# A change to a kernel

A Trainium2 kernel in raw Bass. Each change is traced through the code before it is run; then its result is given, and at the end why.

## The inputs

From the reference program:

~~~python
D_MODEL = 1024
BATCH = 1
SEQ = 1024
DEPTH = 1
N_META = 16
GRID_W = 64
HEAD_DIM = 64
N_Q_HEADS = 8
N_KV_HEADS = 2
GQA_GROUP = N_Q_HEADS // N_KV_HEADS
ATTN_WIDTH = N_Q_HEADS * HEAD_DIM
KV_WIDTH = N_KV_HEADS * HEAD_DIM
FOURIER_GROUPS = 8
FOURIER_GROUP_DIM = 64
FOURIER_WIDTH = FOURIER_GROUPS * FOURIER_GROUP_DIM
MIX_WIDTH = FOURIER_WIDTH + ATTN_WIDTH
IN_WIDTH = 2 * FOURIER_WIDTH + ATTN_WIDTH + 2 * KV_WIDTH + ATTN_WIDTH
SPLIT_POINTS = (FOURIER_WIDTH, 2 * FOURIER_WIDTH, 2 * FOURIER_WIDTH + ATTN_WIDTH,
                2 * FOURIER_WIDTH + ATTN_WIDTH + KV_WIDTH,
                2 * FOURIER_WIDTH + ATTN_WIDTH + 2 * KV_WIDTH)
Q_BLOCK = 128
ROPE_THETA = 10000.0
AXIS_ROT_DIM = HEAD_DIM // 2
AXIS_N_FREQ = AXIS_ROT_DIM // 2
EPS = 1e-6
ATT_HEADS = 8
ATT_WIDTH = ATT_HEADS * HEAD_DIM
CONV_GROUPS = 8
CONV_WIDTH = D_MODEL - ATT_WIDTH
CONV_K = 3
FFN_CONV_K = 3
D_FF = 2816
RMS_EPS = 1e-6
_drawn_inputs = setup_inputs
def setup_inputs(seed=0):
    out = dict(first_inputs(seed))
    for name, value in second_inputs(seed + 1).items():
        if name != "x":
            out[name + "_2"] = value
    return out
def setup_inputs(seed=0):
    import zlib
    import numpy as np
    out = dict(_drawn_inputs(seed))
    spreads = {}
    factors = {'b_fmix': 4.271, 'q_norm_g': 8.0, 'k_norm_g': 8.0}
    for name, (base, spread) in spreads.items():
        noise = np.random.default_rng([zlib.crc32(name.encode()), seed]).standard_normal(out[name].shape)
        drawn = base * np.exp(spread * noise) if base else spread * noise
        out[name] = __import__('jax').numpy.asarray(drawn.astype(out[name].dtype))
    for name, factor in factors.items():
        out[name] = (out[name] * factor).astype(out[name].dtype)
    return out
~~~

## The kernel

This version passes the check below. Parts that the changes do not touch are left out, as marked.

~~~python
from contextlib import ExitStack
import concourse.bass as bass
import numpy as np
from concourse import mybir
F32 = mybir.dt.float32
F32R = mybir.dt.float32r
ALU = mybir.AluOpType
ACT = mybir.ActivationFunctionType
AX = mybir.AxisListType.X
P = 128
D = 1024
KT = D // P
N_TOK = 1024
TT = N_TOK // P
# ... lines 15 to 17 left out
DH = 64
HEADS = 8
KV_HEADS = 2
GROUP = HEADS // KV_HEADS
FW = 512
FOLD = POS // 2
FOLDS = 522
NF = 5
REST = {0: FOLD + 1 - 4 * P, 1: FOLD - 1 - 4 * P}
HALF = FOLD // 2
SLOT = 4 * HALF
# ... lines 29 to 31 left out
KTILES = 9
FF = 2816
FT = FF // P
PAIR = 2 * P
PAIRS = HEADS * TT // 2
NEG = -2.0 ** 100
# ... lines 38 to 40 left out
C_FIN = 0
# ... lines 42 to 49 left out
C_CONV = C_QK2 + 8
# ... lines 51 to 65 left out
U_CONV = 16
# ... lines 67 to 73 left out
def tm_signals():
    groups = [(2 * NF, C_FIN + 4)]
# ... lines 76 to 80 left out
    for units, used in groups:
        for u in range(units):
            if used is not None and u == units - 1:
                out.append(("w_used", used))
            else:
                count += 1
                out.append(("tm_mm", count))
    return out
SEMS = """
zero_set w_staged0 w_staged1 w_hi w_split w_used tm_mm tm_free fm_free nt_in0 nt_in1 nt_xn nt_mm nt_hi nt_free
v_chain a_chain rs_ss rs_y consts vec_zero vec_in vec_t vec_done rope_in cw_zero cw_in cw_mm cw_hi cw_done
fold_sum fold_hi fold_done fpad tm_hi tail_in tail_hi tail_done ch_a ch_out
gate_sig gate_out gate_stored vv_set
# ... lines 94 to 100 stand in the diff
""".split()
def two_block_kernel(nc, a, const, scratch, out):
    ctx = ExitStack()
    with ctx:
        S = {name: ctx.enter_context(nc.semaphore(name)) for name in SEMS}
        TM = tm_signals()
        base = (nc.sbuf_base + 63) // 64 * 64
        def at(name, shape, first, dt=F32):
            size = int(np.prod(shape[1:]))
            assert first + size <= TOP, (name, first + size, TOP)
            return nc.alloc_sbuf_tensor_at(name, shape, dt, offset=base + 4 * first)
# ... lines 112 to 114 left out
        c0 = 10 * SLOT
        IDENT = at("ident", [P, P], c0)
        VEC = at("vectors", [P, 3, VROWS], c0 + 128)
        SS = at("sumsq", [P, 16], c0 + 288)
        LN = at("ln", [P, 16], c0 + 304)
        YY = at("rsqrt_guess", [P, 16], c0 + 320)
        MM = at("mean", [P, 16], c0 + 336)
        YA = at("newton_a", [P, 16], c0 + 352)
        YB = at("newton_b", [P, 16], c0 + 368)
        RSTD = at("rstd", [P, 16], c0 + 384)
        RX = at("rstd_x", [P, 16], c0 + 400)
# ... lines 126 to 132 stand in the diff
        R1 = A0
        R2 = A0 + 17408
        assert TOP - R2 >= 22400 - 64, TOP - R2
        XIN, XN, GB = {}, {}, {}
# ... lines 137 to 144 left out
        AF = at("u_folded", [P, 2, KT, 2 * FOLDS - 2], R1, F32R)
        FC = at("f_in", [P, 2, 2, NF, FW], R2, F32R)
        DE = at("dft", [P, 2, 2, 4, HALF], R1, F32R)
# ... lines 148 to 173 left out
        OT = at("attended", [P, 4, PAIR], T0 + 3624)
        PT = at("probs_t", [P, 2, KTILES, 4 * P], R1, F32R)
        MIXA = at("mixed_a", [P, 2, 4, N_TOK], R1 + 9216, F32R)
        MFR = at("mixed_f_raw", [P, 4, N_TOK], R2)
        MIXF = at("mixed_f", [P, 2, 4, N_TOK], R1, F32R)
# ... lines 179 to 181 left out
        JUNK = at("junk", [P, D], R2 + 15360)
        A2 = at("h2", [P, 2, KT, N_TOK], R1, F32R)
        V2 = at("v2", [P, 2, TT, FW], R2, F32R)
        QT = at("q2_t", [P, 4, N_TOK], R2 + 8192)
# ... lines 186 to 194 stand in the diff
        ATS = at("att_split", [P, 2, 4, N_TOK], R2, F32R)
        CTS = at("conv_split", [P, 2, 4, N_TOK], R2 + 8192, F32R)
        CCB = at("cc", [P, N_TOK], R2 + 16384)
# ... lines 198 to 203 left out
        MR = at("merged_split", [P, 2, KT, N_TOK], R1, F32R)
# ... lines 205 to 210 left out
        FFT = at("ffn_mid", [P, FT, N_TOK], TOP - FT * N_TOK)
# ... lines 212 to 215 left out
        JUNK3 = at("junk3", [P, D], c1 + 12288)
        PB = ctx.enter_context(nc.psum_tensor("psum", [P, 8, 512], F32))
# ... lines 218 to 225 left out
        def plain(r):
            return r.bitcast(F32)
        def tokens_of(u):
            return (META + P * u, P) if u < TT else (0, META)
# ... lines 230 to 235 stand in the diff
        w_dram = weight_chunks(a, const)
        block = ctx.enter_context(nc.Block())
        @block.sync
        def _(sp):
            for c in range(C_UP):
# ... lines 241 to 243 left out
                for first, src in parts:
                    size = int(np.prod(src.shape[1:]))
                    dst = WS[:, c % 2, first:first + size]
                    if len(src.shape) == 3:
                        dst = dst.rearrange("p (k n) -> p k n", k=src.shape[1])
                    sp.dma_start(dst, src).then_inc(S[f"w_staged{c % 2}"], 16)
# ... lines 250 to 263 left out
        def _(pool):
            def split(c, s, r, width, staged, free):
                pool.wait_ge(S[f"w_staged{s}"], staged)
                if free is not None:
                    pool.wait_ge(S["w_used"], free)
                w = width - 8
                pool.tensor_tensor(WR[:, r, 0, w:width], WS[:, s, w:width], ZERO[:, :], ALU.add)
                pool.tensor_scalar(WR[:, r, 0, 0:w], WS[:, s, 0:w], 1.0, 0.0, ALU.mult, ALU.add).then_inc(S["w_hi"], 1)
                pool.wait_ge(S["w_hi"], c + 1)
                pool.tensor_tensor(WR[:, r, 1, 0:width], WS[:, s, 0:width], plain(WR[:, r, 0, 0:width]),
                                   ALU.subtract).then_inc(S["w_split"], 1)
# ... lines 275 to 304 left out
        def _(pe):
# ... lines 306 to 310 left out
            def three(dst, sh, sl, mh, ml, first, last):
                pe.matmul(dst, sh, mh, start=first, stop=False)
                pe.matmul(dst, sh, ml, start=False, stop=False)
                return pe.matmul(dst, sl, mh, start=False, stop=last)
# ... lines 315 to 377 left out
            for h in range(2):
                for kind in range(2):
# ... lines 380 to 382 left out
                    for ct in range(4):
                        n = T_DFT + 16 * h + 4 * kind + ct
                        pe.wait_ge(S["tm_free"], n - 3)
                        for i in range(NF):
                            sh, sl = (FC[:, x, kind, i, P * ct:P * ct + P] for x in range(2))
                            vh, vl = ((v[:, HALF * i:HALF * (i + 1)] for v in (mh, ml)) if i < 4 else
# ... lines 389 to 434 left out
            for f in range(4):
                fm_unit(U_AGATE + f, False, C_AGATE + f, a1_half).then_inc(S["w_used"], 1)
# ... lines 437 to 479 left out
            pe.wait_ge(S["o_out"], PAIRS)
            pe.wait_ge(S["o_lo"], PAIRS)
# ... lines 482 to 497 left out
            for f in range(8):
                fm_unit(U_QK2 + f, f >= 4, C_QK2 + f, a2_half).then_inc(S["w_used"], 1)
            settle(fm=U_CONV)
            def stick_scores(i):
# ... lines 502 to 553 stand in the diff
            for f in range(12):
                fm_unit(U_CONV + f, f >= 4, C_CONV + f, a2_half).then_inc(S["w_used"], 1)
            for f in range(KT):
                u, c = U_MRG + 4 * f, C_MRG + 3 * f
                fm_unit(u, True, c, a2_half).then_inc(S["w_used"], 1)
                fm_unit(u + 1, True, c + 1, a2_half).then_inc(S["w_used"], 1)
# ... lines 560 to 563 left out
                for br, m in enumerate((ATS, CTS)):
                    pe.wait_ge(S["fm_free"], u + 2 + br - 3)
# ... lines 566 to 571 left out
                ins.then_inc(S["w_used"], 1)
# ... lines 573 to 582 left out
            with pe.Fori(0, FT // 2) as i:
                for s in range(4):
                    pe.wait_ge(S["w_split"], i * 4 + (C_UP + s + 1))
                    pe.wait_ge(S["fm_free"], i * 4 + (U_UP + s - 3))
# ... lines 587 to 591 left out
                    ins.then_inc(S["w_used"], 1)
            pe.wait_ge(S["fm_free"], U_UP + 2 * FT)
            for half in range(2):
# ... lines 595 to 597 left out
                def down(j, s, first=False, last=False):
# ... lines 599 to 607 left out
                    ins.then_inc(S["w_used"], 1)
# ... lines 609 to 616 left out
        def _(act):
            chain = [0]
            jobs = [0, 0]
            def link(ins):
                chain[0] += 1
                ins.then_inc(S["a_chain"], 1)
                act.wait_ge(S["a_chain"], chain[0])
# ... lines 624 to 627 left out
            def guess(rows, col, n, scale, by_vector):
# ... lines 629 to 633 left out
                act.activation(YY[0:rows, col:col + n], LN[0:rows, col:col + n], ACT.Exp,
# ... lines 635 to 640 left out
            def load_tile(use, t, src, wait=None):
                if wait is not None:
                    act.wait_ge(S["nt_xn"], wait)
                act.dma_start(XIN[use][0:src.shape[0], (use + t) % 2, :], src).then_inc(S[f"nt_in{(use + t) % 2}"], 16)
            load_tables()
            load_tile(N_U, 0, x_rows(0))
# ... lines 647 to 653 stand in the diff
            act.wait_ge(S["vec_zero"], 1)
            nf = 2 * FT
            act.dma_start(VROW[0:nf, :, :], a["conv_ffn_w_2"][0].rearrange("i (m p) -> m i p", p=P)).then_inc(S["vec_in"], 16)
            act.dma_start(VROW[nf:nf + 4, :, :], a["conv_mix_w_2"][0].rearrange("i (m p) -> m i p", p=P)).then_inc(S["vec_in"], 16)
            act.dma_start(VROW[nf + 4:nf + 8, 0, :], a["b_fmix"][0].rearrange("(m g) d -> m (g d)", g=2)).then_inc(S["vec_in"], 16)
            act.dma_start(CWRAW[:, :, :], const["channel"]).then_inc(S["cw_in"], 16)
# ... lines 660 to 663 left out
            for t in range(KTILES + 1):
# ... lines 665 to 672 left out
                if t:
                    first, rows = tokens_of(t - 1)
                    act.wait_ge(S["nt_mm"], t)
                    act.activation(UT[:, :, first:first + rows], pair_tiles((t - 1) % 2)[:, :, 0:rows],
                                   ACT.Copy).then_inc(S["nt_free"], 1)
# ... lines 678 to 681 left out
            act.dma_start(TAILR[:, :, :], const["dft_tail"]).then_inc(S["tail_in"], 16)
            for j in range(2 * KT):
# ... lines 684 to 686 left out
                act.activation(AF[:, 0, k, FOLDS * h:FOLDS * h + n], FSUM[:, h, 0:n], ACT.Copy).then_inc(S["fold_hi"], 1)
            act.wait_ge(S["cw_mm"], 1)
            for i in range(2):
                act.activation(CW[:, 0, i, :, :], PB[:, i, :].rearrange("p (j n) -> p j n", j=4),
                               ACT.Copy).then_inc(S["cw_hi"], 1)
            act.wait_ge(S["tail_in"], 16)
            act.activation(TAIL[:, 0, :, :], TAILR[:, :, :], ACT.Copy).then_inc(S["tail_hi"], 1)
            act.wait_ge(S["fpad"], 1)
            for u in range(2 * NF):
                h, _, rows = folded(u)
                ready(T_FIN + u)
                act.activation(FC[0:rows, 0, h, u % NF, :], PB[0:rows, tm_bank(T_FIN + u), :],
                               ACT.Copy).then_inc(S["tm_hi"], 1)
            for h in range(2):
                for m in range(8):
# ... lines 702 to 705 left out
                    act.activation(DE[:, 0, m // 4, m % 4, :], PB[:, tm_bank(n), 0:HALF], ACT.Copy).then_inc(S["tm_hi"], 1)
# ... lines 707 to 713 left out
            act.wait_ge(S["w_used"], C_DFT + 4)
# ... lines 715 to 717 left out
            for t in range(KTILES):
# ... lines 719 to 723 left out
                act.activation(A1[:, 0, :, first:first + rows], pair_tiles(n % 2)[:, :, 0:rows],
                               ACT.Copy).then_inc(S["nt_hi"], 1)
            for f in range(4):
                act.wait_ge(S["w_used"], C_FGATE + f + 1)
# ... lines 728 to 738 left out
            for u in range(KTILES + 1):
                if u < KTILES:
                    rows = tokens_of(u)[1]
                    n = T_KV + u
                    col = 8 * (u % 2)
# ... lines 744 to 780 left out
            def probs_hi(i):
# ... lines 782 to 784 left out
                for g in range(3):
# ... lines 786 to 789 left out
                    act.activation(PT[0:rows, 0, kts, P * t:P * t + P],
                                   PB[0:rows, 3 + g, 0:P * (4 if g < 2 else 1)].rearrange("p (k n) -> p k n", n=P),
                                   ACT.Copy).then_inc(S["pt_hi"], 1)
# ... lines 793 to 799 left out
            def attended_hi(p):
                row, col, buf = pair_place(p)
                act.wait_ge(S["o_out"], p + 1)
                act.activation(MIXA[row, 0, p // 8, col], OT[row, buf, :], ACT.Copy).then_inc(S["o_hi"], 1)
# ... lines 804 to 830 left out
            act.wait_ge(S["av_mm"], PAIRS)
            for f in range(4):
                act.activation(MIXF[:, 0, f, :], MFR[:, f, :], ACT.Copy).then_inc(S["mf_hi"], 1)
# ... lines 834 to 841 left out
            def hi_of_tile(n, dst, t):
                act.wait_ge(S["nt_mm"], n + 1)
                act.activation(dst[:, 0, :, P * t:P * t + P], pair_tiles(n % 2), ACT.Copy).then_inc(S["nt_hi"], 1)
            load_tables()
            act.wait_ge(S["tm_free"], T_V2)
            for s in range(TT + 2):
                if s < TT:
                    link(act.activation(JUNK[:, :], H[:, s, :], ACT.Square, accum_out=SS[:, s:s + 1]))
                    guess(P, s, 1, 1.0 / D, False)
                if 1 <= s <= TT:
                    t = s - 1
                    act.wait_ge(S["x1_out"], t + 1)
                    act.dma_start(scratch["x1"][P * t:P * t + P, :], H[:, t, :]).then_inc(S["x1_stored"], 16)
                    link(act.activation(JUNK[:, :], H[:, t, :], ACT.Square, accum_out=SS[:, 8 + t:9 + t]))
# ... lines 856 to 861 stand in the diff
                n = T_V2 + u
                ready(n)
                act.activation(V2[:, 0, u, :], PB[:, tm_bank(n), :], ACT.Copy).then_inc(S["tm_hi"], 1)
            for f in range(8):
# ... lines 866 to 879 stand in the diff
                b = ZL[:, i % 2, 0:n]
                act.wait_ge(S["z_mm"], i + 1)
                if i >= 2:
                    act.wait_ge(S["z_e"], i - 1)
                link(act.activation(b, pair(i % 2)[:, 0:n], ACT.Abs))
                link(act.activation(b, b, ACT.Exp, scale=-1.0))
                act.activation(b, b, ACT.Ln, bias=1.0).then_inc(S["z_l"], 1)
            def weights(i):
# ... lines 888 to 918 stand in the diff
            for f in range(4):
                act.activation(ATS[:, 0, f, :], AT[:, f, :], ACT.Copy).then_inc(S["at_hi"], 1)
            for t in range(TT):
# ... lines 922 to 926 left out
            for f in range(5):
                if f < 4:
                    act.wait_ge(S["w_used"], C_CONV + 3 * f + 1)
                    if f:
                        act.wait_ge(S["fm_free"], U_CONV + 3 * f - 2)
                    act.activation(CCB[:, :], pair((U_CONV + 3 * f) % 4), ACT.Copy).then_inc(S["cv_cc"], 1)
                if f:
                    act.wait_ge(S["fm_free"], U_CONV + 3 * f)
                    act.activation(CTS[:, 0, f - 1, :], CO[:, :], ACT.Copy).then_inc(S["cv_hi"], 1)
            act.wait_ge(S["cv_done"], 4)
            for f in range(KT):
                if f:
                    act.wait_ge(S["mg_out"], f)
                for g in range(2):
                    act.wait_ge(S["w_used"], C_MRG + 3 * f + g + 1)
                    act.activation(MGE[:, g, :], pair((U_MRG + 4 * f + g) % 4), ACT.Sigmoid)\
                       .then_inc(S["fm_free"], 1)
# ... lines 944 to 952 left out
            act.wait_ge(S["w_used"], C_OUT2)
            for f in range(KT + 2):
                if f >= 2:
                    act.wait_ge(S[f"mr_in{f % 2}"], 16 * (f // 2))
                    act.activation(MR[:, 0, f - 2, :], MRR[:, f % 2, :], ACT.Copy).then_inc(S["mr_hi"], 1)
# ... lines 958 to 960 left out
            for m in range(2 * TT):
# ... lines 962 to 964 left out
                act.activation(Y[:, u, FW * c:FW * c + FW], PB[:, tm_bank(n), :], ACT.Copy).then_inc(S["tm_free"], 1)
# ... lines 966 to 987 left out
            with act.Fori(0, FT // 2) as i:
                for s in range(4):
                    q, g = divmod(s, 2)
                    act.wait_ge(S["w_used"], i * 4 + (C_UP + s + 1))
# ... lines 992 to 1039 left out
        def _(v):
# ... lines 1041 to 1046 left out
            def link(ins):
                v.wait_ge(S["v_chain"], mark(ins))
# ... lines 1049 to 1113 left out
            for u in range(2 * NF):
                h, _, rows = folded(u)
# ... lines 1116 to 1147 left out
                v.tensor_tensor(e, pair(f), e, ALU.mult).then_inc(S["fm_free"], 1)
# ... lines 1149 to 1155 left out
            def rotate(n, m, q, t, rows, nh):
                w, col = nh * DH, 8 * (m % 2)
# ... lines 1158 to 1161 left out
            def rotate_rest(n, m, q, t, rows, nh):
                w, col = nh * DH, 8 * (m % 2)
# ... lines 1164 to 1206 left out
            for f in range(4):
                e = GE2[:, f % 2, :]
                v.wait_ge(S["gate_sig"], 4 + f + 1)
                v.tensor_tensor(e, pair(f), e, ALU.mult).then_inc(S["fm_free"], 1)
                v.wait_ge(S["fm_free"], 4 + f + 1)
                v.tensor_scalar(e, e, 1.0, None, ALU.mult).then_inc(S["gate_out"], 1)
            def probs_lo(i):
                t = i % 4
                for g in range(3):
# ... lines 1216 to 1218 left out
                    v.tensor_tensor(PT[0:rows, 1, kts, P * t:P * t + P],
                                    PB[0:rows, 3 + g, 0:P * (4 if g < 2 else 1)].rearrange("p (k n) -> p k n", n=P),
                                    plain(PT[0:rows, 0, kts, P * t:P * t + P]), ALU.subtract).then_inc(S["pt_lo"], 1)
            def attended(p):
                row, col, buf = pair_place(p)
# ... lines 1224 to 1230 left out
                v.tensor_tensor(OT[row, buf, :], OT[row, buf, :], AG[row, b % 2, PAIR * (p % 2):PAIR * (p % 2) + PAIR],
                                ALU.mult).then_inc(S["o_out"], 1)
            def attended_lo(p):
                row, col, buf = pair_place(p)
                v.wait_ge(S["o_hi"], p + 1)
                v.tensor_tensor(MIXA[row, 1, p // 8, col], OT[row, buf, :], plain(MIXA[row, 0, p // 8, col]),
                                ALU.subtract).then_inc(S["o_lo"], 1)
            v.wait_ge(S["gate_stored"], 128)
            v.wait_ge(S["w_used"], C_OUT)
            v.memset(plain(PT[:, :, KTILES - 1, :]), 0.0).then_inc(S["pt_zero"], 1)
            v.wait_ge(S["pt_zero"], 1)
            for i in range(HEADS * TT):
                v.wait_ge(S["sc_mm"], i + 1)
                link(v.reduce_max(MX[:, i % 2:i % 2 + 1], PB[:, 0:3, 0:KPART], mybir.AxisListType.XY))
                v.tensor_scalar(NB[:, i % 2:i % 2 + 1], MX[:, i % 2:i % 2 + 1], -DH ** -0.5, None,
                                ALU.mult).then_inc(S["sc_max"], 1)
# ... lines 1247 to 1260 left out
            for f in range(4):
                v.wait_ge(S["mf_hi"], f + 1)
                v.tensor_tensor(MIXF[:, 1, f, :], MFR[:, f, :], plain(MIXF[:, 0, f, :]), ALU.subtract).then_inc(S["mf_done"], 1)
            v.wait_ge(S["mf_done"], 4)
            for m in range(2 * TT):
# ... lines 1266 to 1268 left out
                v.tensor_tensor(H[:, u, FW * c:FW * c + FW], PB[:, tm_bank(T_OUT + m), :], XR[:, m % 2, :],
                                ALU.add).then_inc(S["tm_free"], 1)
            v.wait_ge(S["gains_in"], 32)
            v.wait_ge(S["tm_free"], T_V2)
            for s in range(TT + 2):
                if s < TT:
                    refine(P, s, 1, 1.0 / D, RSTD[:, s:s + 1])
                    v.scalar_tensor_tensor(out=H[:, s, :], in0=H[:, s, :], scalar=RSTD[:, s:s + 1], in1=GF[:, :],
                                           op0=ALU.mult, op1=ALU.mult).then_inc(S["x1_out"], 1)
# ... lines 1278 to 1283 left out
            v.wait_ge(S["x1_stored"], 16 * TT)
            for u in range(TT):
                n = T_V2 + u
# ... lines 1287 to 1346 stand in the diff
            v.wait_ge(S["gains_in"], 48)
            for t in range(TT + 1):
                if t < TT:
# ... lines 1350 to 1358 left out
            for f in range(5):
                if f < 4:
                    u = U_CONV + 3 * f
                    v.wait_ge(S["w_used"], C_CONV + 3 * f + 2)
                    v.wait_ge(S["cv_cc"], f + 1)
                    v.tensor_tensor(PROD[:, 2:N_TOK + 2], pair((u + 1) % 4), CCB[:, :], ALU.mult).then_inc(S["fm_free"], 1)
                    v.wait_ge(S["fm_free"], u + 1)
                    v.tensor_scalar(CY[:, :], PROD[:, 2:N_TOK + 2], VEC[:, 2, nf + f:nf + f + 1], None,
                                    ALU.mult).then_inc(S["fm_free"], 1)
                    v.wait_ge(S["fm_free"], u + 2)
# ... lines 1369 to 1371 left out
                if f:
                    v.wait_ge(S["cv_hi"], f)
                    v.tensor_tensor(CTS[:, 1, f - 1, :], CO[:, :], plain(CTS[:, 0, f - 1, :]), ALU.subtract).then_inc(S["cv_done"], 1)
                    v.wait_ge(S["cv_done"], f)
                if f < 4:
                    v.wait_ge(S["w_used"], C_CONV + 3 * f + 3)
                    v.tensor_tensor(CO[:, :], pair((u + 2) % 4), CY[:, :], ALU.mult).then_inc(S["fm_free"], 1)
                    v.wait_ge(S["fm_free"], u + 3)
            for f in range(KT):
                u = U_MRG + 4 * f
                v.wait_ge(S["fm_free"], u + 2)
                v.wait_ge(S["w_used"], C_MRG + 3 * f + 3)
                for g in range(2):
                    v.tensor_tensor(MGE[:, g, :], pair((u + 2 + g) % 4), MGE[:, g, :], ALU.mult).then_inc(S["fm_free"], 1)
                v.wait_ge(S["fm_free"], u + 4)
                if f >= 2:
                    v.wait_ge(S[f"mg_st{f % 2}"], 16 * (f // 2))
                v.tensor_tensor(MGO[:, f % 2, :], MGE[:, 0, :], MGE[:, 1, :], ALU.add).then_inc(S["mg_out"], 1)
            for f in range(KT):
                v.wait_ge(S["mr_hi"], f + 1)
                v.tensor_tensor(MR[:, 1, f, :], MRR[:, f % 2, :], plain(MR[:, 0, f, :]), ALU.subtract).then_inc(S["mr_done"], 1)
            v.wait_ge(S["gains2_in"], 32)
            for s in range(TT + 2):
                if s < TT:
# ... lines 1396 to 1399 left out
                    v.tensor_tensor(Y[:, s, :], Y[:, s, :], XRR[:, s % 2, :], ALU.add).then_inc(S["x2_out"], 1)
# ... lines 1401 to 1407 left out
            with v.Fori(0, FT // 2) as i:
                for s in range(4):
# ... lines 1410 to 1413 left out
                    v.scalar_tensor_tensor(out=UB[:, g, 1:N_TOK], in0=up[:, 0:N_TOK - 1], scalar=w1,
                                           in1=UB[:, g, 1:N_TOK], op0=ALU.mult, op1=ALU.add).then_inc(S["up_s"], 1)
                    v.wait_ge(S["up_s"], i * 4 + (s + 1))
                    v.scalar_tensor_tensor(out=UB[:, g, 2:N_TOK], in0=up[:, 0:N_TOK - 2], scalar=w0,
                                           in1=UB[:, g, 2:N_TOK], op0=ALU.mult, op1=ALU.add).then_inc(S["fm_free"], 1)
                    if g:
                        v.wait_ge(S["up_g"], i * 2 + (q + 1))
                        v.tensor_tensor(FFT[:, bass.ds(i * 2 + q, 1), :].rearrange("p a n -> p (a n)"), UB[:, 0, :],
                                        UB[:, 1, :], ALU.mult).then_inc(S["up_f"], 1)
            def mid_lo(half, j, s):
                v.wait_ge(S["dn_hi"], j + (FT * half + 1))
                src = FFT[:, j, FW * half:FW * half + FW] if isinstance(j, int) else \
                    FFT[:, bass.ds(j, 1), FW * half:FW * half + FW].rearrange("p a n -> p (a n)")
                v.tensor_tensor(FS[:, s, 1, :], src, plain(FS[:, s, 0, :]), ALU.subtract).then_inc(S["dn_lo"], 1)
            def finish(half):
                for s in range(4):
# ... lines 1430 to 1434 left out
                    v.tensor_tensor(Y2[:, s, :], Y2[:, s, :], XF[:, m % 2, :], ALU.add).then_inc(S["f_out"], 1)
            v.wait_ge(S["gains3_in"], 16)
            v.wait_ge(S["up_f"], FT + 1)
            for half in range(2):
# ... lines 1439 to 1445 left out
                v.wait_ge(S["w_used"], C_DOWN + FT * (half + 1))
                if half:
                    v.wait_ge(S["f_stored"], 64)
# ... lines 1449 to 1455 stand in the diff
        v = w.rearrange("(k p) n -> p k n", p=P)
        return [(WCH, [(0, v[:, per * j:per * j + per, first:first + n])]) for j in range(KT // per)]
    def feature_tile(w, first):
# ... lines 1459 to 1461 left out
    out += [(SLOT, [(0, const["dft_main"][i])]) for i in range(4)]
# ... lines 1463 to 1471 left out
    for f in range(KT):
        out += [feature_tile(w2, 3072 + P * f), feature_tile(w2, 4096 + P * f)]
        out.append((WCH, [(FW * i, b[:, :, P * f:P * f + P]) for i, b in enumerate(branches)]))
    out += token_major(a["w_out_2"][0], 0, FW) + token_major(a["w_out_2"][0], FW, FW)
    assert len(out) == C_UP
# ... lines 1477 to 1486 stand in the diff
    freqs = 1.0 / (10000.0 ** (np.arange(axis) * 2.0 / (2 * axis)))
    ang = np.concatenate([row[:, None] * freqs, col[:, None] * freqs], axis=-1)
    cos, sin = np.repeat(np.cos(ang), 2, axis=1), np.repeat(np.sin(ang), 2, axis=1)
    sin[:, 0::2] *= -1.0
    rope = np.zeros((P, 2, KTILES, DH), np.float32)
    rope[:, 0, TT] = 1.0
    for t in range(TT):
        rope[:, 0, t], rope[:, 1, t] = cos[P * t:P * t + P], sin[P * t:P * t + P]
    c = np.arange(DH)
    ang = 2 * np.pi * (np.outer(c, c) % DH) / DH
    channel = np.zeros((P, 2, P), np.float32)
    for g in range(2):
        s = slice(DH * g, DH * g + DH)
        channel[s, 0, s], channel[s, 1, s] = np.cos(ang), np.sin(ang)
    main = np.zeros((4, P, 4, HALF), np.float64)
    tail = np.zeros((P, 4, HALF), np.float64)
    for h in range(2):
        freq = 1 + HALF * h + np.arange(HALF)
        for kind in range(2):
            n = np.arange(FOLD + 1) if kind == 0 else np.arange(1, FOLD)
            ang = 2 * np.pi * (np.outer(n, freq) % POS) / POS
# ... lines 1508 to 1514 stand in the diff
        "norm_mix_post_2", "norm_ffn_pre_2", "w_up_2", "conv_ffn_w_2", "w_down_2", "norm_ffn_post_2"]
_SCRATCH = {"mixed_f": (512, N_TOK), "a_gate": (512, N_TOK), "x1": (N_TOK, D), "merged": (D, N_TOK), "x2": (N_TOK, D)}
def kernel(**inputs):
# ... lines 1518 to 1520 left out
    arrays, a, const = {}, {}, {}
    for name in _INS:
        array = np.ascontiguousarray(inputs[name])
        arrays[f"in_{name}"] = array
        a[name] = nc.dram_tensor(f"in_{name}", array.shape, mybir.dt.from_np(array.dtype), kind="ExternalInput").ap()
    for name, array in constants().items():
        arrays[f"const_{name}"] = array
        const[name] = nc.dram_tensor(f"const_{name}", array.shape, F32, kind="ExternalInput").ap()
# ... lines 1529 to 1534 left out
~~~

## The check

Each version is built for the chip and then run in the instruction-level simulator with its race detector on. The run must end, and the outputs must be finite and agree with the reference within bounds. A version can fail by a data race, a semaphore race, a deadlock, NaN or inf, wrong values, a read of memory that it has not written, or a refusal by the build. The simulator fills memory that was never written with NaN and refuses most reads of bytes that still belong to an earlier tile.

## Change 1, to the kernel above

~~~diff
--- before.py
+++ after.py
@@ -94,7 +94,7 @@
 pr_sq pr_rope pr_t pr_hi pr_done kv_khh kv_kll kv_vhi kdup
 sc_mm sc_max sc_exp pt_mm pt_zero pt_hi pt_lo av_mm ag_in0 ag_in1 o_inv o_out o_hi o_lo
 mf_in mf_hi mf_done op_in0 op_in1 gains_in x1_out x1_stored
-st_a st_v z_mm z_l z_e z_w wt_mm wt_hi wt_lo av2_mm at_out ones_set
+causal_in st_a st_v z_mm z_l z_e z_w wt_mm wt_hi wt_lo av2_mm at_out ones_set
 at_hi at_done cv_pad cv_cc cv_out cv_hi cv_done mg_out mg_st0 mg_st1 mr_in0 mr_in1 mr_hi mr_done
 gains2_in xr_in0 xr_in1 x2_out x2_stored
 up_c up_s up_g up_f dn_hi dn_lo dn_ya dn_yv gains3_in xf_in0 xf_in1 f_out f_stored
@@ -126,7 +126,8 @@
         ZERO = at("zero", [P, 8], c0 + 688)
         MX = at("row_max", [P, 2], c0 + 416)
         NB = at("minus_max", [P, 2], c0 + 424)
-        MASK = at("causal_masks", [P, 2, P], c0 + 432)
+        IDR = at("ident_r", [P, P], c0 + 432, F32R)
+        CAUSAL = at("causal", [P, P], c0 + 560, F32R)
         c1 = c0 + 696
         ROPE = at("rope", [P, 4, KTILES, DH], c1)
         A0 = c1 + 4 * KTILES * DH
@@ -186,9 +187,10 @@
         KT2 = at("k2_t", [P, 4, N_TOK], R2 + 12288)
         AT = at("att_t", [P, 4, N_TOK], R2 + 16384)
         WT = at("stick_w_t", [P, 2, TT, 4 * P], R1, F32R)
-        QS2 = at("q2_stack", [P, N_TOK], R1 + 8192, F32R)
-        KHH2 = at("k2_hi_hi", [P, N_TOK], R1 + 9216, F32R)
-        KLL2 = at("k2_lo_lo", [P, N_TOK], R1 + 10240, F32R)
+        QS2 = [at(f"q2_stack{i}", [P, N_TOK], f, F32R) for i, f in enumerate((R1 + 8192, R1 + 16384))]
+        KHH2 = [at(f"k2_hi_hi{i}", [P, N_TOK], f, F32R) for i, f in enumerate((R1 + 9216, c1))]
+        KLL2 = [at(f"k2_lo_lo{i}", [P, N_TOK], f, F32R) for i, f in enumerate((R1 + 10240, c1 + 1024))]
+        CAUSALR = at("causal_raw", [P, P], c1 + 2048)
         ZL = at("softplus_part", [P, 2, N_TOK], R1 + 11264)
         ZS = at("softplus", [P, 2, N_TOK], R1 + 13312)
         ONES = at("ones", [P, N_TOK], R1 + 15360)
@@ -230,6 +232,8 @@
         def pair_place(p):
             r = DH * (p // 4 % 2)
             return slice(r, r + DH), slice(PAIR * (p % 4), PAIR * (p % 4) + PAIR), p % 4
+        def turned(i):
+            return i // TT * (TT // 4 * (TT // 4 + 1) * 2) + sum(t // 4 + 1 for t in range(i % TT))
         def folded(n):
             h, i = divmod(n, NF)
             return h, h * FOLDS + P * i, (P if i < 4 else REST[h])
@@ -502,52 +506,52 @@
                 h, t = divmod(i, TT)
                 n = P * (t + 1)
                 if t == 0:
-                    pe.wait_ge(S["st_a"], 3 * (h + 1))
+                    pe.wait_ge(S["st_a"], 3 * (h + 1) + 2)
                     pe.wait_ge(S["st_v"], 3 * (h + 1))
                 if i >= 2:
                     pe.wait_ge(S["z_e"], i - 1)
                 for b in range((n + FW - 1) // FW):
                     lo, hi = FW * b, min(n, FW * (b + 1))
-                    for x, k2 in enumerate((KHH2, KLL2)):
-                        ins = pe.matmul(PB[:, 2 * (i % 2) + b, 0:hi - lo], QS2[:, P * t:P * t + P], k2[:, lo:hi],
-                                        start=x == 0, stop=x == 1)
+                    q = QS2[h % 2][:, P * t:P * t + P]
+                    pe.matmul(PB[:, 2 * (i % 2) + b, 0:hi - lo], q, KHH2[h % 2][:, lo:hi], start=True, stop=False)
+                    pe.matmul(PB[:, 2 * (i % 2) + b, 0:hi - lo], q, KLL2[h % 2][:, lo:hi], start=False, stop=hi < n)
+                ins = pe.matmul(PB[:, 2 * (i % 2) + b, hi - lo - P:hi - lo], IDR[:, :], CAUSAL[:, :],
+                                start=False, stop=True)
                 ins.then_inc(S["z_mm"], 1)
-            def turn_weights(i, n_before):
+            def turn_weights(i):
                 t = i % TT
                 pe.wait_ge(S["z_w"], i + 1)
                 for g in range(t // 4 + 1):
-                    n = n_before + g
-                    if n >= 3:
-                        pe.wait_ge(S["wt_lo"], n - 2)
+                    n = turned(i) + g
+                    if n >= 2:
+                        pe.wait_ge(S["wt_lo"], n - 1)
                     for kt in range(4 * g, min(4 * g + 4, t + 1)):
-                        ins = pe.transpose(PB[:, 4 + n % 3, P * (kt % 4):P * (kt % 4) + P],
+                        ins = pe.transpose(PB[:, 4 + n % 2, P * (kt % 4):P * (kt % 4) + P],
                                            ZS[:, i % 2, P * kt:P * kt + P], IDENT[:, :])
                     ins.then_inc(S["wt_mm"], 1)
-                return n_before + t // 4 + 1
-            def stick_attend(b, groups):
-                h, c = divmod(b, 2)
-                pe.wait_ge(S["wt_lo"], groups)
-                if b:
-                    pe.wait_ge(S["at_out"], b)
-                n = 4 * c + 4
-                for kt in range(n):
-                    q0 = P * max(0, kt - 4 * c)
+            def stick_attend(p, part):
+                h, c2 = p // 4, 2 * (p % 4)
+                if part == 0:
+                    pe.wait_ge(S["wt_lo"], turned(2 * p + 2))
+                    if p >= 2:
+                        pe.wait_ge(S["at_out"], p - 1)
+                for kt in (range(c2 // 2 + 1), range(c2 // 2 + 1, c2 + 2))[part]:
+                    q0 = P if kt > c2 else 0
                     vh, vl = (V2[:, x, kt, DH * h:DH * h + DH] for x in range(2))
-                    ins = three(PB[0:DH, 7, q0:FW], vh, vl, WT[:, 0, kt, q0:FW], WT[:, 1, kt, q0:FW],
-                                kt == 0, kt == n - 1)
-                ins.then_inc(S["av2_mm"], 1)
-            groups, before = 0, 0
-            for i in range(HEADS * TT):
-                stick_scores(i)
-                if i >= 6 and i % 4 == 2:
-                    stick_attend((i - 6) // 4, before)
-                if i:
-                    groups = turn_weights(i - 1, groups)
-                    if i % 4 == 0:
-                        before = groups
-            groups = turn_weights(HEADS * TT - 1, groups)
-            stick_attend(2 * HEADS - 1, groups)
-            pe.wait_ge(S["at_out"], 2 * HEADS)
+                    wh, wl = (WT[:, x, kt, PAIR * (p % 2) + q0:PAIR * (p % 2) + PAIR] for x in range(2))
+                    ins = three(PB[0:DH, 6 + p % 2, q0:PAIR], vh, vl, wh, wl,
+                                kt == 0, kt == c2 + 1)
+                if part:
+                    ins.then_inc(S["av2_mm"], 1)
+            stick_scores(0)
+            for i in range(HEADS * TT + 4):
+                if i + 1 < HEADS * TT:
+                    stick_scores(i + 1)
+                if i >= 4:
+                    stick_attend((i - 4) // 2, i % 2)
+                if 1 <= i <= HEADS * TT:
+                    turn_weights(i - 1)
+            pe.wait_ge(S["at_out"], PAIRS)
             for t in range(TT):
                 transpose_tile(N_A3 + t, N_A3, N_A3)
             settle(nt=N_A4)
@@ -647,7 +651,6 @@
             load_tile(N_U, 1, x_rows(1))
             act.dma_start(GB[N_U][:, :], a["norm_g"][0, :].partition_broadcast(P)).then_inc(S["consts"], 16)
             act.dma_start(IDENT[:, :], const["ident"]).then_inc(S["consts"], 16)
-            act.dma_start(MASK[:, :, :], const["masks"]).then_inc(S["consts"], 16)
             act.dma_start(ROPER[:, :, :, :], const["rope"]).then_inc(S["rope_in"], 16)
             act.dma_start(GAINS[:, 0, :], a["q_norm_g"][0, :].partition_broadcast(P)).then_inc(S["rope_in"], 16)
             act.dma_start(GAINS[:, 1, :], a["k_norm_g"][0, :].partition_broadcast(P)).then_inc(S["rope_in"], 16)
@@ -856,6 +859,7 @@
                     guess(P, 8 + t, 1, 1.0 / D, False)
                 if s >= 2:
                     hi_of_tile(N_A2 + s - 2, A2, s - 2)
+            act.dma_start(CAUSALR[:, :], const["causal"]).then_inc(S["causal_in"], 16)
             act.wait_ge(S["x1_stored"], 16 * TT)
             act.wait_ge(S["nt_free"], N_A3)
             for u in range(TT):
@@ -866,14 +870,16 @@
                 act.wait_ge(S["w_used"], C_QK2 + f + 1)
                 act.activation((QT if f < 4 else KT2)[:, f % 4, :], pair((U_QK2 + f) % 4), ACT.Copy,
                                scale=DH ** -0.5 if f < 4 else 1.0).then_inc(S["fm_free"], 1)
-            def stacks(h):
+            def stack_part(h, part):
                 r = DH * (h % 2)
-                act.wait_ge(S["fm_free"], U_CONV)
-                if h:
-                    act.wait_ge(S["z_mm"], TT * h)
-                act.activation(QS2[r:r + DH, :], QT[r:r + DH, h // 2, :], ACT.Copy).then_inc(S["st_a"], 1)
-                for q in (r, DH - r):
-                    act.activation(KHH2[q:q + DH, :], KT2[r:r + DH, h // 2, :], ACT.Copy).then_inc(S["st_a"], 1)
+                if h >= 2:
+                    act.wait_ge(S["z_mm"], TT * (h - 1))
+                    act.wait_ge(S["st_v"], 3 * (h - 1))
+                if part == 0:
+                    act.activation(QS2[h % 2][r:r + DH, :], QT[r:r + DH, h // 2, :], ACT.Copy).then_inc(S["st_a"], 1)
+                else:
+                    q = (r, DH - r)[part - 1]
+                    act.activation(KHH2[h % 2][q:q + DH, :], KT2[r:r + DH, h // 2, :], ACT.Copy).then_inc(S["st_a"], 1)
             def soft_part(i):
                 t = i % TT
                 n = P * (t + 1)
@@ -888,31 +894,35 @@
                 n = P * (i % TT + 1)
                 act.wait_ge(S["z_e"], i + 1)
                 act.activation(ZS[:, i % 2, 0:n], ZS[:, i % 2, 0:n], ACT.Exp).then_inc(S["z_w"], 1)
-            def weights_hi(i, n):
+            def weights_hi(i):
                 t, c = i % TT, i % 4
-                if c == 0 and i:
-                    act.wait_ge(S["av2_mm"], i // 4)
+                if c % 2 == 0 and i >= 4:
+                    act.wait_ge(S["av2_mm"], i // 2 - 1)
                 for g in range(t // 4 + 1):
+                    n = turned(i) + g
                     w = min(4, t + 1 - 4 * g)
-                    act.wait_ge(S["wt_mm"], n + g + 1)
+                    act.wait_ge(S["wt_mm"], n + 1)
                     act.activation(WT[:, 0, 4 * g:4 * g + w, P * c:P * c + P],
-                                   PB[:, 4 + (n + g) % 3, 0:P * w].rearrange("p (k n) -> p k n", n=P),
+                                   PB[:, 4 + n % 2, 0:P * w].rearrange("p (k n) -> p k n", n=P),
                                    ACT.Copy).then_inc(S["wt_hi"], 1)
-                return n + t // 4 + 1
-            groups = 0
-            act.wait_ge(S["w_used"], C_CONV)
+            act.wait_ge(S["causal_in"], 16)
+            act.activation(CAUSAL[:, :], CAUSALR[:, :], ACT.Copy).then_inc(S["st_a"], 1)
+            act.activation(IDR[:, :], IDENT[:, :], ACT.Copy).then_inc(S["st_a"], 1)
+            act.wait_ge(S["fm_free"], U_CONV)
+            for part in range(3):
+                stack_part(0, part)
             for i in range(HEADS * TT + 2):
                 if i < HEADS * TT:
-                    if i % TT == 0:
-                        stacks(i // TT)
                     soft_part(i)
-                if i >= 2:
-                    groups = weights_hi(i - 2, groups)
                 if 1 <= i <= HEADS * TT:
                     weights(i - 1)
+                if i >= 2:
+                    weights_hi(i - 2)
+                if i % TT < 3 and i < (HEADS - 1) * TT:
+                    stack_part(i // TT + 1, i % TT)
             def x1_rows(t):
                 return scratch["x1"][P * t:P * t + P, :]
-            act.wait_ge(S["at_out"], 2 * HEADS)
+            act.wait_ge(S["at_out"], PAIRS)
             act.dma_start(GB[N_A3][:, :], a["norm_mix_pre_2"][0, :].partition_broadcast(P)).then_inc(S["gains_in"], 16)
             load_tile(N_A3, 0, x1_rows(0))
             load_tile(N_A3, 1, x1_rows(1))
@@ -1287,60 +1297,56 @@
                 v.wait_ge(S["tm_hi"], 2 * NF + 16 + u + 1)
                 v.tensor_tensor(V2[:, 1, u, :], PB[:, tm_bank(n), :], plain(V2[:, 0, u, :]), ALU.subtract)\
                  .then_inc(S["tm_free"], 1)
-            def stacks_lo(h):
+            def stack_part_lo(h, part):
                 r = DH * (h % 2)
-                v.wait_ge(S["st_a"], 3 * h + 3)
-                src, khh = KT2[r:r + DH, h // 2, :], plain(KHH2[r:r + DH, :])
-                v.tensor_tensor(QS2[DH - r:P - r, :], QT[r:r + DH, h // 2, :], plain(QS2[r:r + DH, :]),
-                                ALU.subtract).then_inc(S["st_v"], 1)
-                for q in (r, DH - r):
-                    v.tensor_tensor(KLL2[q:q + DH, :], src, khh, ALU.subtract).then_inc(S["st_v"], 1)
+                v.wait_ge(S["st_a"], 3 * h + part + 3)
+                if part == 0:
+                    v.tensor_tensor(QS2[h % 2][DH - r:P - r, :], QT[r:r + DH, h // 2, :], plain(QS2[h % 2][r:r + DH, :]),
+                                    ALU.subtract).then_inc(S["st_v"], 1)
+                else:
+                    q = (r, DH - r)[part - 1]
+                    v.tensor_tensor(KLL2[h % 2][q:q + DH, :], KT2[r:r + DH, h // 2, :], plain(KHH2[h % 2][r:r + DH, :]),
+                                    ALU.subtract).then_inc(S["st_v"], 1)
             def exponent(i):
-                t = i % TT
-                n = P * (t + 1)
+                n = P * (i % TT + 1)
                 z, l, s = pair(i % 2)[:, 0:n], ZL[:, i % 2, 0:n], ZS[:, i % 2, 0:n]
                 v.wait_ge(S["z_l"], i + 1)
                 if i >= 2:
-                    v.wait_ge(S["wt_mm"], turned[i - 2])
+                    v.wait_ge(S["wt_mm"], turned(i - 1))
                 link(v.scalar_tensor_tensor(out=s, in0=z, scalar=0.0, in1=l, op0=ALU.max, op1=ALU.add))
-                diag = ZS[:, i % 2, P * t:P * t + P]
-                link(v.tensor_tensor(diag, diag, MASK[:, 0, :], ALU.mult))
-                link(v.tensor_tensor_scan(ZL[:, i % 2, n - 1::-1],
-                                          ONES[:, 0:n], ZS[:, i % 2, n - 1::-1], 0.0, ALU.mult, ALU.add))
-                link(v.tensor_tensor(s, z, l, ALU.subtract))
-                v.tensor_tensor(diag, diag, MASK[:, 1, :], ALU.add).then_inc(S["z_e"], 1)
-            def weights_lo(i, n):
+                link(v.tensor_tensor_scan(ZL[:, i % 2, n - 1::-1], ONES[:, 0:n], ZS[:, i % 2, n - 1::-1], 0.0,
+                                          ALU.mult, ALU.add))
+                v.tensor_tensor(s, z, l, ALU.subtract).then_inc(S["z_e"], 1)
+            def weights_lo(i):
                 t, c = i % TT, i % 4
                 for g in range(t // 4 + 1):
+                    n = turned(i) + g
                     w = min(4, t + 1 - 4 * g)
-                    v.wait_ge(S["wt_hi"], n + g + 1)
+                    v.wait_ge(S["wt_hi"], n + 1)
                     v.tensor_tensor(WT[:, 1, 4 * g:4 * g + w, P * c:P * c + P],
-                                    PB[:, 4 + (n + g) % 3, 0:P * w].rearrange("p (k n) -> p k n", n=P),
+                                    PB[:, 4 + n % 2, 0:P * w].rearrange("p (k n) -> p k n", n=P),
                                     plain(WT[:, 0, 4 * g:4 * g + w, P * c:P * c + P]), ALU.subtract).then_inc(S["wt_lo"], 1)
-                return n + t // 4 + 1
-            turned, groups = [], 0
-            for i in range(HEADS * TT):
-                groups += i % TT // 4 + 1
-                turned.append(groups)
+            def attended2(p):
+                row, col, _ = pair_place(p)
+                v.wait_ge(S["av2_mm"], p + 1)
+                v.tensor_copy(AT[row, p // 8, col], PB[0:DH, 6 + p % 2, 0:PAIR])\
+                 .then_inc(S["at_out"], 1)
             v.wait_ge(S["w_used"], C_CONV)
             v.memset(ONES[:, :], 1.0).then_inc(S["ones_set"], 1)
             v.wait_ge(S["ones_set"], 1)
-            groups = 0
-            def attended2(b):
-                h, c = divmod(b, 2)
-                r = DH * (h % 2)
-                v.wait_ge(S["av2_mm"], b + 1)
-                v.tensor_copy(AT[r:r + DH, h // 2, FW * c:FW * c + FW], PB[0:DH, 7, :]).then_inc(S["at_out"], 1)
+            for part in range(3):
+                stack_part_lo(0, part)
             for i in range(HEADS * TT + 2):
                 if i < HEADS * TT:
-                    if i % TT == 0:
-                        stacks_lo(i // TT)
                     exponent(i)
                 if i >= 2:
-                    groups = weights_lo(i - 2, groups)
-                if i >= 6 and i % 4 == 2 and i < HEADS * TT:
-                    attended2((i - 6) // 4)
-            attended2(2 * HEADS - 1)
+                    weights_lo(i - 2)
+                if i >= 6 and i % 2 == 0:
+                    attended2((i - 6) // 2)
+                if 1 <= i % TT <= 3 and i < (HEADS - 1) * TT:
+                    stack_part_lo(i // TT + 1, i % TT - 1)
+            attended2(PAIRS - 2)
+            attended2(PAIRS - 1)
             for f in range(4):
                 v.wait_ge(S["at_hi"], f + 1)
                 v.tensor_tensor(ATS[:, 1, f, :], AT[:, f, :], plain(ATS[:, 0, f, :]), ALU.subtract).then_inc(S["at_done"], 1)
@@ -1449,7 +1455,7 @@
                 for t in range(4):
                     v.tensor_copy(Y2[:, t, FW:D], PB[:, 2 * t + 1, :]).then_inc(S["dn_yv"], 1)
             finish(1)
-N_CONSTS = 3
+N_CONSTS = 2
 def weight_chunks(a, const):
     def token_major(w, first, n):
         per = WCH // n
@@ -1477,10 +1483,8 @@
     return out
 def constants():
     ident = np.eye(P, dtype=np.float32)
-    masks = np.zeros((P, 2, P), np.float32)
     q, k = np.arange(P)[:, None], np.arange(P)[None, :]
-    masks[:, 0] = k < q
-    masks[:, 1] = np.where(k < q, 0.0, NEG)
+    causal = np.where(k < q, 0.0, NEG).astype(np.float32)
     grid, axis = 64, 16
     j = np.arange(N_TOK)
     row, col = j // grid - (N_TOK // grid) // 2, j % grid - grid // 2
@@ -1508,7 +1512,7 @@
             table = (np.sin(ang) if kind else np.cos(ang)) / np.sqrt(POS * DH)
             main[2 * h + kind] = table[:4 * P].reshape(4, P, HALF).transpose(1, 0, 2)
             tail[:len(n) - 4 * P, 2 * h + kind] = table[4 * P:]
-    return {"ident": ident, "masks": masks, "rope": rope, "channel": channel,
+    return {"ident": ident, "causal": causal, "rope": rope, "channel": channel,
             "dft_main": main.reshape(4, P, SLOT).astype(np.float32), "dft_tail": tail.astype(np.float32)}
 _INS = ["x", "meta_tokens", "norm_g", "w_in", "w_fmix", "b_fmix", "q_norm_g", "k_norm_g", "w_out", "final_g",
         "norm_mix_pre_2", "w_in_2", "conv_mix_w_2", "w_att_branch_2", "w_conv_branch_2", "w_out_2",
~~~

### Trace

1. Hunks in order.
 - SEMS: adds `causal_in`.
 - Constants area: MASK (c0+432, 256 words) becomes IDR (c0+432, 128) and CAUSAL (c0+560, 128), both F32R.
 - Buffers: QS2, KHH2 and KLL2 become pairs, the second copies at R1+16384, c1 and c1+1024; CAUSALR sits at c1+2048.
 - `turned(i)` becomes a closed form.
 - PE: scores gain a causal matmul. Transposes use banks 4 and 5; attention uses banks 6 and 7 in 256-column pieces.
 - ACT: the masks DMA goes, the causal DMA is added, stacks are split into parts, `weights_hi` is reindexed.
 - DVE: the same splits, and the mask operations go.
 - Constants: N_CONSTS 3 to 2, `causal` replaces `masks`.

2. Space. CAUSAL ends at c0+688, where ZERO starts; ZERO ends at c0+696 = c1. ROPE spans c1 to c1+4·9·64 = c1+2304 = A0 = R1. CAUSALR ends at c1+2176, inside ROPE. QS2[1] spans R1+16384 to R1+17408 = R2. ONES spans R1+15360 to R1+16384. Apart from KHH2[1], KLL2[1] and CAUSALR inside ROPE, nothing in this set overlaps.

3. Does anything still use ROPE when KHH2[1], KLL2[1] and CAUSALR are written? ROPE serves `rotate_rest` in block one. The causal DMA is issued on ACT after the loop in which ACT waits `x1_out` up to 8; those increments come from DVE after `v.wait_ge(S["tm_free"], T_V2)`, long after the rotations. DVE's q and k tiles feed the scores that feed H, so ROPE's reads have completed. KHH2[1] is written later still. Closed.

4. R1+16384 region: A2 is [P,2,8,1024] = 16384 words, so it ends at R1+16384, below QS2[1]. MIXA ends at R1+9216+8192 = R1+17408, so QS2[1] lies on its tail; MIXA was read by the output projection before H. ACT writes QS2[1] after `fm_free` U_CONV. Closed.
 WT, at R1 to R1+8192, and the first stacks overlay A2. Is A2 still being read by PE when they are written? ACT waits `fm_free >= U_CONV`, which counts the copies of all eight QK2 units, each after `w_used`. But the `a2_half` reads recur in the later `fm_unit(U_CONV + f, ...)`, so A2 is live through the convolution and merge, while WT at R1 overwrites it. The prior code has the same WT, QS2 and ZL there, and `transpose_tile(N_A3 + t, ...)` follows the stick loop and rebuilds A2. The lines `for t in range(TT): transpose_tile(N_A3 + t, N_A3, N_A3)` close it.

5. N_CONSTS: ACT's `consts` DMAs were GB, IDENT and MASK = 3; now GB and IDENT = 2. `const["causal"]` is a [128,128] array and CAUSALR is [P,P]. No printed line still names MASK or `const["masks"]`. `S["causal_in"]` is declared and waited at 16. `np` and NEG are in scope. Consistent.

6. `turned(i)`: groups before unit i. Per head, t//4+1 sums to 4·1+4·2 = 12. Formula: TT//4 = 2, and 2·3·2 = 12. `turned(8)` = 12, `turned(4)` = 4. DVE's old `turned[i-2]` counted groups through i-2, which is `turned(i-1)`. Right.

7. st_a counts. ACT: CAUSAL 1, IDR 2, head 0 to 5, head h to 3h+5. PE waits `3*(h+1)+2` = 5 for head 0. DVE part p waits 3h+p+3: part 0 needs 3 (QS2 hi, third increment), part 1 needs 4, part 2 needs 5. KLL2 part 1 (q=r) reads KHH2 rows r, the fourth increment. Part 2 reads the same rows. All match ACT's order. In parts 0 and 2 the operands' start partitions, r or 64−r, differ between output and inputs; the two SBUF inputs of each subtraction start at r alike.

8. Does ACT's second stack depend on itself? `stack_part(1, part)` runs at i=0,1,2. `h>=2` waits `z_mm >= TT*(h-1)`: h=2 is staged at i=8..10 and needs z_mm 8, so head 0's scores (units 0 to 7) are done; and `st_v >= 3*(h-1)` = 3, so DVE is through with head 0's KHH2. For h=2, buffer 0 was last used by head 0. Good. DVE writes QS2/KLL2 after st_a, which follows those waits. On the DVE side head h's parts run at i%8 = 1..3.

9. Deadlock check around PE. At PE trip i: scores(i+1), attend, turn(i−1). scores(i+1) for i≥1 waits `z_e >= i`, meaning units 0..i−1 through exponent. turn(i−1) needs z_w i, from `weights(i-1)` in ACT trip i after `soft_part(i)`. soft_part(i) needs z_mm i+1, which PE issued in trip i−1, and z_e i−1. Consistent.
 scores at head start: PE trip 7 issues scores(8), needing st_a 8 and st_v 6. ACT gave those in trips 0..2, DVE in 1..3. For scores(16) in trip 15: ACT in trips 8..10 waits z_mm 8 and st_v 3. Fine.
 DVE: exponent(i) waits `wt_mm >= turned(i-1)`, so unit i−2 turned; PE turns i−2 in trip i−1, before trip i. z_l i+1 needs ACT soft_part(i), in turn scores(i), from PE trip i−1. Trip i−1's scores(i) comes before attend and turn(i−2). No cycle yet.

10. Attend. PE trip i≥4: p=(i−4)//2, part i%2. Trip 4: p=0, part 0, waits `wt_lo >= turned(2)` = 2. weights_lo(1) is in DVE trip 3, needing wt_hi from ACT weights_hi(1), trip 3, needing turn(1), PE trip 2. DVE's exponent(3) before it needs scores(3), PE trip 2. Fine. p≥2 waits at_out p−1; at p=2 (trip 8), attended2(0) is in DVE trip 6, needing av2_mm 1 from PE trip 5. DVE trip 6 exponent(6) needs scores(6), trip 5. Fine.
 WT reuse: weights_hi(i), c even, i≥4, waits av2_mm i//2−1. i=4: 1, from p=0 at PE trip 5; ACT trip 6. weights_hi(4) writes columns 0..127 of slot c=0, used by p=0. i=6: av2_mm 2. Slots are P·(i%4), with pair p at PAIR·(p%2). Matches.
 DVE's WT lo writes follow wt_hi. Last: PE trip 67 is p=31, part 1; loop range is 68. DVE attends i=6..64 even: p=0..29, then 30 and 31. All 32.

11. DVE trips run to 65; weights_lo(63) in trip 65, then attended2(30), (31). p=30 part 0 in PE trip 64 waits wt_lo turned(62), from weights_lo(61), DVE trip 63. p=31 waits `turned(64)` = 96, from DVE trip 65; at_out ≥ 30, from DVE trip 64, precedes. attended2(29) needs PE trip 63. Closed.

12. PE banks. turn: n≥2 waits wt_lo n−1, so group n−2 is evacuated. In turn(i−1) with two groups, n and n+1 wait only on groups of earlier units, unit i−2: weights_lo(i−2) runs in DVE trip i after exponent(i), which needs scores(i), already issued. With t=7: turned(7)=10, groups 10 and 11 wait wt_lo 9, 10; group 9 belongs to unit 6. With ACT: trip i does weights(i−1) before weights_hi(i−2). PE turn(i−1) needs z_w(i−1) and wt_lo of i−2; ACT weights_hi(i−2) needs only turn(i−2). But weights_hi(i−2) can wait av2_mm (i−2)//2−1: i=6 gives 1, PE trip 5, before turn(5) in trip 6. Fine.
 Banks 6/7: p and p+2 share a bank, gated by at_out p−1, which is attended2(p−2). Right. Hidden earlier users of 6/7 ended through `fm_free` and `tm_free`; PE passed `settle(fm=U_CONV)`.

13. Accumulation in the score bank. `start=True` clears the bank's bits for the quadrants; KHH2 sets the columns, KLL2 adds. Then causal adds at `hi-lo-P:hi-lo` of the last b. `stop=hi < n`: last b has stop False, closed by the causal matmul. n=128: columns 0:128. n=640: b=1, hi−lo=128, columns 0:128. Good. The value: IDR.T @ CAUSAL = causal[q,k]; −2^100 is exact at any mantissa width. z ≈ −2^100 + s.

14. Do the values survive? soft_part: Abs gives 2^100, Exp(−2^100)=0, Ln(1)=0. s = max(z,0)+0 = 0, so the diagonal's masked softplus is 0, as MASK[:,0] gave. Then z − l = −2^100, exp 0. In a fully masked row (unit 0, row 0) it is all zero, as before. Finite: 0·2^100 never occurs, since identity zeros times −2^100 give ±0. Are the scan outputs and z − l finite? Yes. z is read directly from PSUM by DVE, twice, before z_e; scores(i+2) waits z_e. ACT's Abs finished by z_l.

15. Is `z` read by DVE beside PE's writes to another bank? Score pair banks 0/1 and 2/3 alternate. PE writes scores(i+1) only after z_e i. No shared bank.

16. exponent's ZL/ZS ordering: ACT soft_part(i) rewrites ZL after z_e i−1. ZS[i%2] is overwritten by exponent(i) after unit i−2 is turned; ACT's Exp precedes that through z_w. The last subtract reads ZL after `link`. Closed.

17. F32R written by ACT copies: IDR and CAUSAL are rounded producers, as `f32r` operands elsewhere are. IDENT is read long after `consts`, on which earlier transposes depended. PE waits st_a 5 before reading either, and ACT's queue is in order. AT overlays: AT at R2+16384 does not meet QT or KT2. `attended2` copies partitions 0..63 to row r, as before; `pair_place(p)` gives row by p//4%2 and columns PAIR·(p%4), feature tile p//8. Correct.

18. Removed waits. ACT's `w_used` C_CONV before the loop is replaced by `fm_free` U_CONV. Are WT, ZL and the stacks safe over A2 by it? The last QK2 `fm_free` needs that unit's `w_used`, C_QK2+8 = C_CONV, which ACT itself waited. Before it, CAUSAL and IDR go to the old MASK place, not A2. DVE retains its C_CONV wait before ONES. Closed.

19. Weighing. The riskiest new accesses are the PE bank rotation from three to two and the early stacking of the next head; `pe.wait_ge(S["wt_lo"], n - 1)` and `act.wait_ge(S["st_v"], 3 * (h - 1))` close them. Low-order cover: when DVE rewrites KLL2[h%2], PE's reads are ended by ACT's z_mm wait, seen through st_a. No fault was found, so the forecast is a pass.

Verdict before the run: it passes the check (chance of passing: 80 in 100).

### Result

The version passed the check.

## Why change 1 passed

A near version failed with a data race:

~~~text
PsumBankConflict: PSUM bank conflict (core 0): PE WRITE(psum) and the earlier DVE READ(psum) both use PSUM bank 7, partitions 0-31, and nothing orders them: the earlier instruction is DVE instruction #933 and engine PE is only synchronized with DVE instructions through #931.
Prior Instruction I-14933 : DVE TensorCopy wait:S[av2_mm]>=1 out=[dt.float32@att_t_116_set:[[4096, 64], [1, 256]]] in=[dt.float32@psum_set+3584:[[4096, 64], [1, 256]]]  update:S[at_out]++1
[cut]
~~~

From that version to this one (the hunks that bear on the fault; one other is left out):

~~~diff
--- before.py
+++ after.py
@@ -524,8 +524,8 @@
                 for g in range(t // 4 + 1):
                     n = turned(i) + g
-                    if n >= 3:
-                        pe.wait_ge(S["wt_lo"], n - 2)
+                    if n >= 2:
+                        pe.wait_ge(S["wt_lo"], n - 1)
                     for kt in range(4 * g, min(4 * g + 4, t + 1)):
-                        ins = pe.transpose(PB[:, 4 + n % 3, P * (kt % 4):P * (kt % 4) + P],
+                        ins = pe.transpose(PB[:, 4 + n % 2, P * (kt % 4):P * (kt % 4) + P],
                                            ZS[:, i % 2, P * kt:P * kt + P], IDENT[:, :])
                     ins.then_inc(S["wt_mm"], 1)
@@ -540,5 +540,5 @@
                     vh, vl = (V2[:, x, kt, DH * h:DH * h + DH] for x in range(2))
                     wh, wl = (WT[:, x, kt, PAIR * (p % 2) + q0:PAIR * (p % 2) + PAIR] for x in range(2))
-                    ins = three(PB[0:DH, 7, PAIR * (p % 2) + q0:PAIR * (p % 2) + PAIR], vh, vl, wh, wl,
+                    ins = three(PB[0:DH, 6 + p % 2, q0:PAIR], vh, vl, wh, wl,
                                 kt == 0, kt == c2 + 1)
                 if part:
@@ -904,5 +904,5 @@
                     act.wait_ge(S["wt_mm"], n + 1)
                     act.activation(WT[:, 0, 4 * g:4 * g + w, P * c:P * c + P],
-                                   PB[:, 4 + n % 3, 0:P * w].rearrange("p (k n) -> p k n", n=P),
+                                   PB[:, 4 + n % 2, 0:P * w].rearrange("p (k n) -> p k n", n=P),
                                    ACT.Copy).then_inc(S["wt_hi"], 1)
             act.wait_ge(S["causal_in"], 16)
@@ -1325,10 +1325,10 @@
                     v.wait_ge(S["wt_hi"], n + 1)
                     v.tensor_tensor(WT[:, 1, 4 * g:4 * g + w, P * c:P * c + P],
-                                    PB[:, 4 + n % 3, 0:P * w].rearrange("p (k n) -> p k n", n=P),
+                                    PB[:, 4 + n % 2, 0:P * w].rearrange("p (k n) -> p k n", n=P),
                                     plain(WT[:, 0, 4 * g:4 * g + w, P * c:P * c + P]), ALU.subtract).then_inc(S["wt_lo"], 1)
             def attended2(p):
                 row, col, _ = pair_place(p)
                 v.wait_ge(S["av2_mm"], p + 1)
-                v.tensor_copy(AT[row, p // 8, col], PB[0:DH, 7, PAIR * (p % 2):PAIR * (p % 2) + PAIR])\
+                v.tensor_copy(AT[row, p // 8, col], PB[0:DH, 6 + p % 2, 0:PAIR])\
                  .then_inc(S["at_out"], 1)
             v.wait_ge(S["w_used"], C_CONV)
~~~

The easiest place to break is the PSUM bank of the attention output. PE starts pair p+1 without waiting for DVE's copy of pair p: `pe.wait_ge(S["at_out"], p - 1)` runs only for `p >= 2` and covers copies 0 to p-2. So adjacent pairs must not share a bank. `PB[0:DH, 6 + p % 2, q0:PAIR]` keeps them apart, and pair p returns to the bank of p-2, whose copy that wait has ordered.

The near version put both pairs in halves of bank 7. Its message names DVE's TensorCopy with `wait:S[av2_mm]>=1`, so pair 0's copy, #933, against a PE write of bank 7, partitions 0-31, with PE synchronized only through #931. The write is not named; likely it is a matmul of pair 1, which has no `at_out` wait. Disjoint columns did not help: by the PSUM page of the Trainium skill, engines collide by bank and quadrant, not by address.

Using bank 6 needs the transposes out of it: `4 + n % 3` reached 4, 5 and 6. With `4 + n % 2`, group n reuses the bank of n-2, and `pe.wait_ge(S["wt_lo"], n - 1)` waits for that group's last reader. ACT and DVE index by the same `n % 2`.

On a chip. No chip run of this version is shown, and a pass in the simulator leaves that open.

The trace in hindsight. The forecast was right. Step 12 decided it: "p and p+2 share a bank, gated by at_out p−1", which is copies 0 to p-2. Step 19 instead ranked the transpose rotation and early stacking as riskiest.

One statement is false. Step 14: "0·2^100 never occurs". It does occur: the off-diagonal zeros of `IDR` multiply the `NEG` entries of `CAUSAL`; the products are zero and finite, so the conclusion stands.

Steps 4 and 12 rest partly on left-out lines: the rebuilding of A2, and the end of earlier use of banks 6 and 7. The pass settles both for the simulator only.

To carry over. When an accumulator is split into alternating pieces and the wait lets one piece run ahead, check that the pieces lie in different PSUM banks or quadrants, not just different columns, and that any bank taken over has been given up by its former users with their waits tightened to match.
